# A change to a kernel

A Trainium2 kernel in raw Bass. Each change is traced through the code before it is run; then its result is given, and at the end why.

## The inputs

From the reference program:

~~~python
D_MODEL = 2048
BATCH = 1
SEQ = 512
DEPTH = 1
DEC_BATCH = 1
DEC_SEQ = 32
PAST_LEN = 512
CHUNK = 64
CONV_DIM = D_MODEL // 2
CONV_WIDTH = 31
GLA_HEADS = 4
GLA_DK = D_MODEL // 16
GLA_DV = D_MODEL // 8
GLA_RANK = 16
GLA_TAU = 16.0
QK_DIM = GLA_HEADS * GLA_DK
V_DIM = GLA_HEADS * GLA_DV
IN_COLS = 2 * CONV_DIM + 2 * QK_DIM + 2 * V_DIM + GLA_RANK
PEER_HEADS = 8
PEER_NKEYS = 128
PEER_TOPK = 16
PEER_DKEY = 256
PEER_BLOCK = 128
N_EXPERTS = PEER_NKEYS * PEER_NKEYS
LN_EPS = 1e-5
ALPHA = (2.0 * DEPTH) ** 0.25
BETA = (8.0 * DEPTH) ** -0.25
kernel_name = 'hymba_conformer_gla_peer_stream'
_drawn_inputs = setup_inputs
def setup_inputs(seed: int = 0) -> dict:
    key = jax.random.key(seed)
    ks = jax.random.split(key, 24)
    nrm = lambda i, shape, s: jax.random.normal(ks[i], shape, jnp.float32) * s
    dsc = D_MODEL ** -0.5
    w_in = jnp.concatenate([
        nrm(0, (DEPTH, D_MODEL, CONV_DIM), dsc * BETA),
        nrm(1, (DEPTH, D_MODEL, CONV_DIM), dsc),
        nrm(2, (DEPTH, D_MODEL, 2 * QK_DIM), dsc),
        nrm(3, (DEPTH, D_MODEL, V_DIM), dsc * BETA),
        nrm(4, (DEPTH, D_MODEL, V_DIM + GLA_RANK), dsc),
    ], axis=-1)
    return {
        'x_prompt': nrm(5, (BATCH, SEQ, D_MODEL), 1.0),
        'x_sample': nrm(6, (DEC_BATCH, DEC_SEQ, D_MODEL), 1.0),
        'state_conv': nrm(7, (DEPTH, DEC_BATCH, CONV_WIDTH - 1, CONV_DIM), 0.5),
        'state_gla': nrm(8, (DEPTH, DEC_BATCH, GLA_HEADS, GLA_DK, GLA_DV), 0.5),
        'w_in': w_in,
        'conv_w': nrm(9, (DEPTH, CONV_WIDTH, CONV_DIM), CONV_WIDTH ** -0.5),
        'conv_b': nrm(10, (DEPTH, CONV_DIM), 0.02),
        'conv_ln_g': 1.0 + nrm(11, (DEPTH, CONV_DIM), 0.02),
        'conv_ln_b': nrm(12, (DEPTH, CONV_DIM), 0.02),
        'gla_gate_w': nrm(13, (DEPTH, GLA_RANK, QK_DIM), GLA_RANK ** -0.5),
        'gla_gate_b': 1.0 + nrm(14, (DEPTH, QK_DIM), 0.1),
        'gla_norm_g': 1.0 + nrm(15, (DEPTH, V_DIM), 0.02),
        'w_out': nrm(16, (DEPTH, D_MODEL, D_MODEL), dsc * BETA),
        'ln1_g': 1.0 + nrm(17, (DEPTH, D_MODEL), 0.02),
        'ln1_b': nrm(18, (DEPTH, D_MODEL), 0.02),
        'peer_w_query': nrm(19, (DEPTH, D_MODEL, PEER_HEADS * PEER_DKEY), dsc),
        'peer_sub_keys': nrm(20, (DEPTH, PEER_HEADS, 2, PEER_NKEYS, PEER_DKEY // 2), (PEER_DKEY // 2) ** -0.5),
        'peer_u': nrm(21, (DEPTH, N_EXPERTS, D_MODEL), dsc),
        'peer_v': nrm(22, (DEPTH, N_EXPERTS, D_MODEL), BETA),
        'ln2_g': 1.0 + nrm(23, (DEPTH, D_MODEL), 0.02),
        'ln2_b': jax.random.normal(jax.random.fold_in(key, 99), (DEPTH, D_MODEL), jnp.float32) * 0.02,
    }
def setup_inputs(seed=0):
    import zlib
    import numpy as np
    out = dict(_drawn_inputs(seed))
    spreads = {}
    factors = {'conv_ln_g': 3.089,
     'conv_ln_b': 3.152,
     'gla_norm_g': 3.164,
     'ln2_g': 2.882,
     'ln2_b': 2.846}
    for name, (base, spread) in spreads.items():
        noise = np.random.default_rng([zlib.crc32(name.encode()), seed]).standard_normal(out[name].shape)
        drawn = base * np.exp(spread * noise) if base else spread * noise
        out[name] = __import__('jax').numpy.asarray(drawn.astype(out[name].dtype))
    for name, factor in factors.items():
        out[name] = (out[name] * factor).astype(out[name].dtype)
    return out
~~~

## The kernel

This version passes the check below. Parts that the changes do not touch are left out, as marked.

~~~python
from contextlib import ExitStack
import numpy as np
import concourse.bass as bass
from concourse import mybir
from concourse.alu_op_type import AluOpType as ALU
F32 = mybir.dt.float32
F32R = mybir.dt.float32r
BF16 = mybir.dt.bfloat16
U32 = mybir.dt.uint32
I32 = mybir.dt.int32
ACT = mybir.ActivationFunctionType
AX = mybir.AxisListType.X
P = 128
TP, TS = 512, 32
T = TP + TS
TH = T // 2
D = 2048
KT = D // P
CONV, CW = 1024, 31
CT = CONV // P
NPAD = CW - 1
EXT = NPAD + TP + NPAD + TS
YL = EXT - NPAD
HEADS, DK, DV, RANK = 4, 128, 256, 16
TAU = 16.0
CH = 64
NC = TP // CH
# ... lines 28 to 64 left out
class Counts:
    def __init__(self, eng):
        self.eng, self.base, self.loops = eng, {}, []
    def value(self, sem):
# ... lines 69 to 76 left out
    def done(self, ins, sem):
        self.inc(ins, sem)
        self.eng.wait_ge(sem, self.value(sem))
    def lag(self, ins, sem):
        self.inc(ins, sem)
        v = self.value(sem)
# ... lines 83 to 92 left out
        self.before = dict(self.c.base)
# ... lines 94 to 103 left out
def program(nc, xT, w_in, w_f, w_out, w_q, u_t, v_t, conv_state, conv_w, conv_vec, gla_state,
# ... lines 105 to 107 left out
    with ctx:
# ... lines 109 to 111 left out
        def sem(name):
            return ctx.enter_context(nc.semaphore(name))
# ... lines 114 to 120 left out
        xh = at("xh", [P, KT, T], F32R, X0)
        xl = at("xl", [P, KT, T], F32R, X1)
# ... lines 123 to 140 left out
        state = at("state", [P, NC + 1, DV], F32, M1)
        kdN = at("kdN", [CH, NC + 1, P], F32, M1 + 9216)
# ... lines 143 to 148 left out
        vN = at("vN", [CH, NC + 1, DV], F32, S0 + 6016)
        scT = at("scT", [CH, NC + 1, CH], F32, S0 + 15232)
        dist1 = at("dist1", [P, T], F32, S0 + 17536)
        s_new = at("s_new", [P, DV], F32, S0 + 19712)
        cwt = at("cwt", [P, CT, CW], F32, S0 + 20768)
        dist = [dist0, dist1]
        stmp = at("stmp", [CH, NC + 1, CH], F32, M1 + 9216)
        hf = at("hf", [P, CT, T], F32, M1 + CT * ROW)
        E0 = M0 + CT * ROW
        ext = at("ext", [P, 2, EXT], F32, E0)
# ... lines 159 to 161 left out
        cst = at("cst", [P, CT, NPAD], F32, E1)
        cpo = at("cpo", [P, 2, CT, NPAD], F32, E1 + CT * NPAD * 4)
        assert E1 + 3 * CT * NPAD * 4 <= M0 + 14 * ROW
# ... lines 165 to 220 left out
        assert M0 + 4 * ROW <= HG and HG + EG * ROWD <= M0 + 4 * ROW + 2 * HK * TH * 4
# ... lines 222 to 231 left out
        XT = HK * TH * 4
        t1h, t1l, t2h = [at(n, [P, HK, TH], F32R, M0 + 4 * ROW + j * XT) for j, n in enumerate(("t1h", "t1l", "t2h"))]
        t2l, t4h, t4l = [at(n, [P, HK, TH], F32R, M1 + j * XT) for j, n in enumerate(("t2l", "t4h", "t4l"))]
        xt_raw = at("xt_raw", [P, HK, TH], F32, M1 + 3 * XT)
        wraw2 = at("wraw2", [P, KT, P], F32, M1 + 3 * XT)
        assert 4 * ROW + 3 * XT == KT * ROW and 4 * XT == KT * ROW
        ps = ctx.enter_context(nc.psum_tensor("ps", [P, 8, 512], F32))
        x_in = [sem(f"x_in{i}") for i in range(4)]
        consts_in, wf_in, keys_in = sem("consts_in"), sem("wf_in"), sem("sub_keys_in")
        w_in_s = [sem("w_slot0_in"), sem("w_slot1_in")]
        whi, wlo = sem("w_hi_split"), sem("w_lo_split")
        mm = sem("tile_mm_done")
        x_hi, x_lo = sem("x_hi_split"), sem("x_lo_split")
        f_mm, f_out, z_out, ones_set = sem("f_mm"), sem("f_out"), sem("z_out"), sem("ones_set")
        dve, act = sem("dve_step"), sem("act_step")
        gz_mm, soft, gz_ra, gz_rd = sem("gate_mm"), sem("softplus"), sem("gate_read_act"), sem("gate_read_dve")
        vt_mm, vt_out, kt_mm, kt_out = sem("v_turned"), sem("v_out"), sem("k_turned"), sem("k_out")
        dist_s, decay_s, qke, sc_mm, sc_out = (
            sem("distances"), sem("decays"), sem("qk_decayed"), sem("score_mm"), sem("score_out"))
        qb_s, kd_s, p_mm, p_out, o_mm, o_out, rs_mm, head_out = (
# ... lines 252 to 257 stand in the diff
            sem("conv_square_used"), sem("conv_stored"),
            sem("conv_sums"), sem("conv_mean_mm"), sem("conv_stats_moved"), sem("conv_normed"),
            sem("conv_silu"), sem("mix_hi"), sem("head_mix_ready"),
            sem("conv_mix_ready"))
        tap_s, hf_st, hf_in = sem("conv_tap"), sem("head_stored"), sem("heads_back")
        yf_in = [sem("conv_back0"), sem("conv_back1")]
        r_s, rsq_s, rsq_u, rst_s, rmean_mm, x2n_s, x2a_s, x2h_s, x2_s, sc_set = (
            sem("residual_ready"), sem("residual_square"), sem("residual_square_used"), sem("norm1_sums"),
            sem("norm1_mean_mm"), sem("x2_normed"), sem("x2_scaled"), sem("x2_hi"), sem("x2_ready"),
            sem("score_pad_set"))
        inv_s, root_s = sem("inverse_variance"), sem("inverse_deviation")
        q_out, s_mm, s_out, topk_s, gd_s, ge_s, picks_s = (
            sem("q_out"), sem("key_scores"), sem("key_scores_out"), sem("head_picked"), sem("gate_diff"),
            sem("gate_exp"), sem("picks_ready"))
        zero_set, g_zero, g_ids, g_put, pk_s = (
            sem("zeros_set"), sem("g_cleared"), sem("g_indices"), sem("g_scattered"), sem("rest_packed"))
        h_st = [sem("h_stored0"), sem("h_stored1")]
# ... lines 275 to 306 left out
        NZ, NCV, NO, NQ = 6 * HEADS, 2 * CT, KT, 2 * PH
        A_OUT, A_Q, A_U = NZ + NCV, NZ + NCV + NO, NZ + NCV + NO + NQ
        BLK = 10
        assert BLK * HEADS == A_OUT and 2 * HEADS == CT
        A_V = A_U + KU
        D0 = A_V
        halves = [slice(h * TH, (h + 1) * TH) for h in range(2)]
        e_state, e_sample = NPAD + TP, NPAD + TP + NPAD
        LAST = HEADS - 1
        def n_conv(c):
            return A_OUT - 4 if c == CT - 1 else BLK * (c // 2) + 2 * (c % 2)
        def n_head(h, j):
            return BLK * h + 4 + j - (2 if h == LAST and j < 4 else 0)
        chunks = [(c, c * CH, CH) for c in range(NC)] + [(NC, TP, TS)]
        def parts(a):
            return a.rearrange("p (h t) -> p h t", h=2)
        def zr(u):
# ... lines 324 to 329 stand in the diff
        TURN = 2
        def f(ap):
            return ap.bitcast(F32)
        def raw(t, half):
            w = (wraw[:, 1], wraw[:, 0], wraw2[:])[t % 3]
            return w[:, half * HK:(half + 1) * HK]
        def op_part(w, q):
            return w[:, q // 2, (q % 2) * HK:(q % 2 + 1) * HK]
        def x_part(a, c, h):
            return a[:, c * HK:(c + 1) * HK, halves[h]]
        op_temp = ps[:, 6:8, :].rearrange("p b (k c) -> p (b k) c", c=P)
        def op_src(kind, i):
            return {1: lambda: raw(2 * i, 0), 2: lambda: raw(2 * i, 1), 3: lambda: raw(2 * i, 1),
                    4: lambda: raw(2 * i + 1, 1), 5: lambda: op_temp, 6: lambda: op_temp,
                    7: lambda: raw(2 * i + 1, 0)}[kind]()
        def bank(kind):
            return ps[:, {1: 4, 6: 4, 2: 1, 4: 2, 3: 2, 5: 3, 7: 5}[kind], 0:TH]
# ... lines 347 to 350 left out
        def _(sp):
            def load(dst, src, s):
                sp.dma_start(dst, src).then_inc(s, 16)
            def tile(src, u):
                load(wraw[:, u], src, w_in_s[u])
# ... lines 356 to 363 left out
            for dst, src in ((ident, ident_in), (iota, iota_in), (cvec, conv_vec), (gb, gate_b), (ng, norm_g),
                             (lvec, ln_vec), (masks, masks_in), (gw, gate_w), (cwt, conv_w)):
                load(dst[:], src, consts_in)
            def stream(src, n0, i0, i1):
                s = pairs(src)
# ... lines 369 to 372 left out
            i_last = BLK * LAST // 2
# ... lines 374 to 405 left out
            for t in range(2 * NP):
                if t < 2:
                    sp.wait_ge(wlo, A_U + KU - t)
                elif t == 2:
# ... lines 410 to 461 left out
            def v_group_in(g, last=False):
                for m in range(EG):
# ... lines 464 to 467 left out
                    elif m < 6:
                        h_pair(g + 1, m - 2)
                    elif not last:
# ... lines 471 to 482 left out
        def _(pool):
            nc.gpsimd.memset(ones[:], 1.0).then_inc(ones_set, 1)
            def lo(n, u, freed):
# ... lines 486 to 488 left out
                for k in range(0, KT, 4):
                    part = slice(k, k + 4)
                    ins = nc.gpsimd.tensor_tensor(wl[:, u, part], wraw[:, u, part], f(wh[:, u, part]), ALU.subtract)
# ... lines 492 to 506 left out
            for k in range(KT):
                pool.wait_ge(x2h_s, k + 1)
                nc.gpsimd.tensor_tensor(xl[:, k], x2t[k % NX][:], f(xh[:, k]), ALU.subtract).then_inc(x2_s, 1)
# ... lines 510 to 524 left out
            for b in range(NB):
                to, fr = slice(b * TS, (b + 1) * TS), slice(b * XSLOTS, (b + 1) * XSLOTS)
                for dst, src in ((x_ids, r_ids), (x_hid, r_hid), (x_gate, r_gate)):
                    nc.gpsimd.dma_start(dst[to], src[:, fr]).then_inc(pk_s, 16)
            pool.wait_ge(g_zero, 16 * 2 * NG)
            pool.wait_ge(pk_s, 16 * 3 * NB)
            def put(idx, gate):
                nc.gpsimd.indirect_dma_start(
                    g_elem, bass.IndirectOffsetOnAxis(ap=idx, axis=0), gate, None,
# ... lines 534 to 558 left out
        def _(pe):
            mat = nc.tensor.matmul
            def job(u, n, ah, al, out, waits, first_k=None, ks=range(KT), begin=True, end=True, split=None):
                if begin:
                    s, v = split or (wlo, n + 1)
                    pe.wait_ge(s, v)
                    for s, v in waits:
                        pe.wait_ge(s, v)
                for k in ks:
                    if first_k:
                        first_k(k)
                    for w, m in ((wh, ah), (wh, al), (wl, ah)):
                        for h in range(2):
                            ins = mat(out[:, h], w[:, u, k], m[:, k, halves[h]],
                                      start=(begin and k == ks[0] and w is wh and m is ah),
                                      stop=(end and k == ks[-1] and w is wl))
                if end:
                    ins.then_inc(mm, 1)
            pe.wait_ge(wf_in, 16)
            for k in range(KT):
                if k % 4 == 0:
                    pe.wait_ge(x_in[k // 4], 16)
                for h in range(2):
                    ins = mat(ps[0:RANK, 4 + h, 0:TH], wf_raw[:, k], x_raw[:, k, halves[h]],
                              start=(k == 0), stop=(k == KT - 1))
            ins.then_inc(f_mm, 1)
            def mean_mm(s1, s2, b, wait, value, done):
                pe.wait_ge(wait, value)
                for j, s in enumerate((s1, s2)):
                    for i in range(2):
                        ins = mat(ps[:, b + 2 * j + i, 0:TH], ones[:], s[:, halves[i]], start=True, stop=True)
                ins.then_inc(done, 1)
            def conv_waits(c, gate):
# ... lines 592 to 598 stand in the diff
                if h == LAST:
                    if i < 8:
                        head_job(h, 4 + i // 4, ks=range(4 * q, 4 * q + 4), begin=(q == 0), end=(q == 3))
                    return
# ... lines 603 to 616 stand in the diff
                    c, gate = CT - 1, j - 4
                    job(gate, n_conv(c) + gate, xh, xl, zr(gate), conv_waits(c, gate),
                        ks=range(8 * q, 8 * q + 8), begin=(q == 0), end=(q == 1))
                    return
                head_job(h, j, ks=range(8 * q, 8 * q + 8), begin=(q == 0), end=(q == 1))
            def gates(h):
                pe.wait_ge(f_out, 1)
                pe.wait_ge(consts_in, 16 * 9)
                if h:
                    pe.wait_ge(inv_s, h)
                for i in range(2):
                    ins = mat(ps[:, 4 + i, 0:TH], gw[:, h], flr[:, halves[i]], start=True, stop=True)
                ins.then_inc(gz_mm, 1)
            def gla(h):
                if h < LAST:
                    gates(h)
                    head_job(h, 1)
                vg_pieces(h, 0)
                for l in range(7):
# ... lines 636 to 644 left out
                    for c, t0, n in chunks:
                        if c == NC and l == 0:
                            continue
                        bank, col = (b, c * CH) if c < NC else (b + 1, 0)
# ... lines 649 to 652 left out
                pe.wait_ge(z_out, 6 * h + 4)
                pe.wait_ge(sc_out, 7 * h + 7)
                for c in range(NC):
                    for v in range(2):
                        col = (c % 2) * DV + v * P
# ... lines 658 to 660 left out
                conv_piece(h, 0)
                pe.wait_ge(vt_out, 2 * h + 1)
                for v in range(2):
                    ins = nc.tensor.transpose(ps[0:TS, 4, v * P:v * P + P], z[:, 2 + v, TP:T], ident[:])
                ins.then_inc(vt_mm, 1)
                conv_piece(h, 1)
                pe.wait_ge(kd_s, h + 1)
                pe.wait_ge(vt_out, 2 * h + 2)
                for c, t0, n in chunks:
                    ins = nc.tensor.transpose(ps[0:n, 4 + c // 4, (c % 4) * P:(c % 4) * P + P],
                                              ke[0][:, t0:t0 + n], ident[:])
                ins.then_inc(kt_mm, 1)
                conv_piece(h, 2)
                pe.wait_ge(kt_out, h + 1)
                for c in range(NC):
                    ins = mat(ps[:, 4 + c // 2, (c % 2) * DV:(c % 2 + 1) * DV], kdN[:, c], vN[:, c],
# ... lines 677 to 683 stand in the diff
                pe.wait_ge(p_out, 2 * h + 2)
                def o_ps(v, c, t0, n):
                    return ps[:, 4 + v, t0:t0 + n] if c < NC else ps[:, 6, v * TS:(v + 1) * TS]
                def o_scores(v):
                    for c, t0, n in chunks:
                        mat(o_ps(v, c, t0, n), vN[0:n, c, v * P:(v + 1) * P], scT[0:n, c, 0:n],
                            start=(c == 0 or (c == NC and v == 0)), stop=False)
                def o_states(v):
                    for c, t0, n in chunks[1:]:
                        ins = mat(o_ps(v, c, t0, n), state[:, c % NC, v * P:(v + 1) * P], qe[1][:, t0:t0 + n],
                                  start=False, stop=(c == NC - 1 or (c == NC and v == 1)))
                    return ins
                o_scores(0)
                conv_piece(h, 5)
                o_scores(1)
                o_states(0)
                conv_piece(h, 6)
                ins = o_states(1)
                ins.then_inc(o_mm, 1)
                conv_piece(h, 7)
                pe.wait_ge(o_out, h + 1)
                for i in range(2):
                    for v in range(2):
                        ins = mat(ps[:, 4 + i, 0:TH], ones[:], ke[v][:, halves[i]], start=(v == 0), stop=(v == 1))
                ins.then_inc(rs_mm, 1)
                if h == LAST:
                    pe.wait_ge(z_out, NZ)
                    mean_mm(csum1, csum2, 0, cst_s, 1, cmean_mm)
                for i in range(8, 16):
                    if h + 1 == LAST and i == 12:
                        gates(LAST)
                    conv_piece(h, i)
            pe.wait_ge(x_lo, 4)
# ... lines 717 to 723 stand in the diff
                gla(h)
            def w_out_k(k):
                if k >= CT:
                    pe.wait_ge(mix_s, 1 + (k >= 12))
                else:
                    pe.wait_ge(mixc_s, k + 1)
            for u in range(2):
                job(u, A_OUT + u, mh, ml, zr(u), [(stat_s, 1)], w_out_k, ks=range(CT, KT), end=False)
            for k in range(CT - 4):
                for u in range(2):
                    job(u, A_OUT + u, mh, ml, zr(u), [], w_out_k, ks=range(k, k + 1), begin=False, end=False)
            for u in range(2):
                job(u, A_OUT + u, mh, ml, zr(u), [], w_out_k, ks=range(CT - 4, CT), begin=False)
            with pe.Fori(1, NO // 2) as i:
                for u in range(2):
                    job(u, i * 2 + (A_OUT + u), mh, ml, zr(u), [(r_s, i * 2 + (u - 1))])
# ... lines 740 to 742 left out
            def q_job(u, n):
                job(u, n + A_Q, xh, xl, zr(u), [(q_out, n - 1)])
# ... lines 745 to 753 left out
            for k in range(KT - 6):
                for u in range(2):
                    job(u, A_Q + u, xh, xl, zr(u), [(r_s, NO)], x2_k, ks=range(k, k + 1), begin=(k == 0), end=False)
            for u in range(2):
                job(u, A_Q + u, xh, xl, zr(u), [], x2_k, ks=range(KT - 6, KT), begin=False)
# ... lines 759 to 767 left out
            with pe.Fori(0, KU // 4) as i:
                for w in range(4):
                    n = i * 4 + w
                    job(w % 2, n + A_U, xh, xl, zr(w % 2), [(h_out, n + 1)])
# ... lines 772 to 781 left out
            def pair(i, first=False):
                n = [n_op(kind, 0) + 1 if first else i * 7 + j for j, kind in enumerate((1, 2, 4, 5, 6, 3, 7))]
                product(1, n[0], [] if first else [(blk_sum, i * 7 - 6)],
                        x_part(xh, 0, 0), x_part(xl, 0, 0), op_slot(1, 0))
                product(2, n[1], [(h_out, KU + 1)] if first else [(blk_sum, i * 7 - 5)],
                        x_part(xh, 1, 0), x_part(xl, 1, 0), op_slot(2, 0))
# ... lines 788 to 793 left out
                product(3, n[5], [] if first else [(blk_sum, i * 7)],
                        x_part(xh, 1, 1), x_part(xl, 1, 1), op_slot(3, 0))
                product(7, n[6], [(xt_lo, 4)] if first else [],
                        x_part(xh, 0, 1), x_part(xl, 0, 1), op_slot(7, 0))
# ... lines 798 to 863 left out
        def _(a):
            C = Counts(a)
            go = nc.scalar.activation
            def hi(n, u, freed):
# ... lines 868 to 870 left out
                go(wh[:, u], wraw[:, u], ACT.Copy).then_inc(whi, 1)
            a.sem_inc(h_out, 2)
            for i in range(4):
                a.wait_ge(x_in[i], 16)
                go(xh[:, 4 * i:4 * i + 4], x_raw[:, 4 * i:4 * i + 4], ACT.Copy).then_inc(x_hi, 1)
# ... lines 876 to 878 left out
            go(parts(flr[:]), ps[0:RANK, 4:6, 0:TH], ACT.Copy).then_inc(f_out, 1)
# ... lines 880 to 883 left out
            def root_to_psum(buf, n):
                a.wait_ge(inv_s, n + 1)
                go(yr(1), parts(buf[:]), ACT.Sqrt).then_inc(root_s, 1)
            def gla_state_in(h):
                a.dma_start(state[:, 0], gla_state[:, h]).then_inc(gs_in, 16)
# ... lines 889 to 891 left out
            def conv_value(c):
                n = n_conv(c)
                a.wait_ge(mm, n + 1)
                hi(n + 2, 0, None)
            def conv_gate(c):
                n, e = n_conv(c) + 1, c % 2
# ... lines 898 to 900 left out
                go(ext[:, e, NPAD:NPAD + TH], ps[:, 2, 0:TH], ACT.Sigmoid)
                go(ext[:, e, NPAD + TH:e_state], ps[:, 3, 0:TP - TH], ACT.Sigmoid)
                go(ext[:, e, e_sample:EXT], ps[:, 3, TP - TH:TH], ACT.Sigmoid).then_inc(sg_s, 1)
                hi(n + 2, 1, None)
            def conv_square(c):
                a.wait_ge(yf_s, c + 1)
                a.dma_start(yf_dram[c], yfb[:, c % 2]).then_inc(yf_st, 16)
                if c:
                    a.wait_ge(csq_u, c)
                go(csq[:], yfb[:, c % 2], ACT.Square).then_inc(csq_s, 1)
            for c in range(2):
                conv_value(c)
                conv_gate(c)
            def evict(h, j):
                n = n_head(h, j)
                a.wait_ge(mm, n + 1)
                if h:
# ... lines 918 to 924 stand in the diff
                a.wait_ge(dist_s, 7 * h + l + 1)
                n = TP if l == 0 else T
                go(dist[l % 2][:, 0:n], dist[l % 2][:, 0:n], ACT.Exp, scale=1.0 / TAU).then_inc(decay_s, 1)
            def gla(h):
                nxt = 2 * h + 2 if h + 1 < HEADS else None
                if h:
                    a.wait_ge(head_out, h)
                    a.dma_start(hf_dram[:, 2 * h - 2:2 * h], z[:, 2:4]).then_inc(hf_st, 16)
                evict(h, 0)
                a.wait_ge(gz_mm, h + 1)
                C.done(go(parts(qe[0][:]), yr(0), ACT.Abs, bias=gb[:, h:h + 1]), gz_ra)
                C.done(go(qe[0][:], qe[0][:], ACT.Exp, scale=-1.0), act)
# ... lines 937 to 945 stand in the diff
                decay(h, 4)
                evict(h, 3)
                decay(h, 5)
                a.wait_ge(sc_mm, 7 * h + 5)
                go(qe[0][:], bcum[:], ACT.Exp, scale=1.0 / TAU).then_inc(decay_s, 1)
                if nxt:
                    evict(h, 4)
                else:
                    conv_value(CT - 1)
                a.wait_ge(dist_s, 7 * h + 7)
                go(dist[0][:], dist[0][:], ACT.Exp, scale=1.0 / TAU).then_inc(decay_s, 1)
                if nxt:
                    evict(h, 5)
                else:
                    conv_gate(CT - 1)
                a.wait_ge(vt_mm, 2 * h + 1)
                go(vN[:, 0:NC].rearrange("p (b c) v -> p b (c v)", c=2), ps[0:CH, 4:8, :], ACT.Copy).then_inc(vt_out, 1)
                a.wait_ge(vt_mm, 2 * h + 2)
                go(vN[0:TS, NC], ps[0:TS, 4, 0:DV], ACT.Copy).then_inc(vt_out, 1)
                a.wait_ge(kt_mm, h + 1)
                go(kdN[:, 0:NC].rearrange("p (b c) v -> p b (c v)", c=4), ps[0:CH, 4:6, :], ACT.Copy)
                go(kdN[0:TS, NC], ps[0:TS, 6, 0:P], ACT.Copy).then_inc(kt_out, 1)
                if nxt:
                    conv_value(nxt)
                else:
                    evict(h, 4)
                a.wait_ge(p_out, 2 * h + 2)
                a.dma_start(gla_p[:, h], state[:, NC]).then_inc(st_out, 16)
# ... lines 974 to 981 left out
                for v in range(2):
                    go(z[:, 2 + v, 0:TP], ps[:, 4 + v, :], ACT.Copy)
                    go(ke[v][:, 0:TP], ps[:, 4 + v, :], ACT.Square)
                go(z[:, 2:4, TP:T], ps[:, 6, 0:2 * TS].rearrange("p (v t) -> p v t", v=2), ACT.Copy)
                for v in range(2):
                    ins = go(ke[v][:, TP:T], ps[:, 6, v * TS:(v + 1) * TS], ACT.Square)
                ins.then_inc(o_out, 1)
                if not nxt:
                    conv_square(CT - 1)
                    evict(h, 5)
# ... lines 992 to 995 left out
                    for i in range(2):
                        r = slice(i * CT // 2, (i + 1) * CT // 2)
# ... lines 998 to 1010 left out
            for i in range(2):
                if i:
                    root(sum2, HEADS)
                go(mh[:, CT + 4 * i:CT + 4 * i + 4], hf[:, 4 * i:4 * i + 4], ACT.Copy).then_inc(mixh_s, 1)
            for c in range(CT + 1):
                if c < CT:
                    a.wait_ge(ycn_s, c + 1)
                    go(yf[:, c], yf[:, c], ACT.Silu, scale=cvec[:, 1, c:c + 1],
                       bias=cvec[:, 2, c:c + 1]).then_inc(ysilu_s, 1)
                if c:
                    a.wait_ge(ysilu_s, c)
                    go(mh[:, c - 1], yf[:, c - 1], ACT.Copy).then_inc(mixh_s, 1)
# ... lines 1023 to 1035 left out
            for k in range(KT + 1):
# ... lines 1037 to 1040 left out
                if k:
                    a.wait_ge(x2a_s, k)
                    go(xh[:, k - 1], x2t[(k - 1) % NX][:], ACT.Copy).then_inc(x2h_s, 1)
            a.wait_ge(sc_set, 1)
            def q_evict(u, n, hi_next):
# ... lines 1046 to 1048 left out
                go(parts(qT[:, u]), zr(u), ACT.Copy).then_inc(q_out, 1)
                if hi_next:
                    hi(n + (A_Q + 2), u, None)
            def score_evict(n, slot, first=False):
# ... lines 1053 to 1055 left out
                go(sc[:, slot, 0:4].rearrange("p q k -> p (q k)"), ps[:, 4 + 2 * (slot % 2), :], ACT.Copy)
                go(sc[0:TS, slot, 4], ps[0:TS, 5 + 2 * (slot % 2), 0:P], ACT.Copy).then_inc(s_out, 1)
# ... lines 1058 to 1069 left out
            def u_tile(n, w, first):
# ... lines 1071 to 1073 left out
                C.done(go(parts(hb[:, w // 2, w % 2]), zr(w % 2), ACT.Gelu), h_out)
# ... lines 1075 to 1078 left out
            def x_sum_hi(to, n):
                a.wait_ge(xt_s, n)
                go(to, xt_raw[:], ACT.Copy).then_inc(xt_hi, 1)
            def op_round(kind, i):
# ... lines 1083 to 1092 left out
                go(op_part(wh, q), op_src(kind, i), ACT.Copy).then_inc(op_hi, 1)
# ... lines 1094 to 1120 left out
            x_sum_hi(x_part(xh, 0, 1), 4)
            for i in range(NP):
# ... lines 1123 to 1125 left out
                go(hblk(i, 0, 0), bank(1), ACT.Copy).then_inc(part_s, 1)
# ... lines 1127 to 1138 left out
            for e in range(EG):
                a.wait_ge(wp_s, e + 1)
                go(Wh[0][:, e], wt[e % 2][:], ACT.Copy).then_inc(wh_s, 1)
# ... lines 1142 to 1145 left out
            def w_round(g, v, es):
                for e in es:
                    a.wait_ge(wp_s, g * EG + (EG + e + 1))
                    go(Wh[v][:, e], wt[e % 2][:], ACT.Copy).then_inc(wh_s, 1)
# ... lines 1150 to 1183 left out
        def _(v_):
            C = Counts(v_)
            tt_, ts_, stt_, cp = (nc.vector.tensor_tensor, nc.vector.tensor_scalar,
# ... lines 1187 to 1193 left out
            for i in range(4):
                s = slice(4 * i, 4 * i + 4)
                v_.wait_ge(x_hi, i + 1)
                C.inc(tt_(xl[:, s], x_raw[:, s], f(xh[:, s]), ALU.subtract), x_lo)
# ... lines 1198 to 1200 left out
            nc.vector.memset(keep[:, 0:TP:CH], 0.0)
            nc.vector.memset(keep[:, TP:TP + 1], 0.0)
            C.done(nc.vector.memset(scT[:], 0.0), dve)
            v_.wait_ge(consts_in, 16 * 9)
            def blocks(ap, l):
                m = LEVELS[l]
                n = (TP if m == CH // 2 else T) // (2 * m)
                return ap[:, 0:n * 2 * m].rearrange("p (n two m) -> p n two m", two=2, m=m), n, m
            def gla(h):
                q, k, c1 = z[:, 0], z[:, 1], 2 * h + (h < LAST)
                if h == LAST:
                    conv_rows(c1)
                    conv_taps(c1, 0, 4)
                v_.wait_ge(gz_ra, h + 1)
                C.done(ts_(parts(bcum[:]), yr(0), gb[:, h:h + 1], 0.0, ALU.add, ALU.min), gz_rd)
                if h < LAST:
                    conv_add_square(c1 - 1)
                    conv_rows(c1)
                    conv_taps(c1, 0, 4)
# ... lines 1220 to 1228 left out
                def take_scores(l):
                    v_.wait_ge(sc_mm, 7 * h + l + 1)
                    b = 4 + 2 * (l % 2)
                    m8 = masks[:, l:l + 1].to_broadcast([CH, NC, CH])
                    src = ps[0:CH, b, :].rearrange("p (c t) -> p c t", c=NC)
                    if l == 0:
                        C.done(tt_(scT[:, 0:NC], src, m8, ALU.mult), sc_out)
                        return
                    tt_(stmp[:, 0:NC], src, m8, ALU.mult)
                    dst = scT if l == 1 else stmp
                    C.done(tt_(dst[0:TS, NC, 0:TS], ps[0:TS, b + 1, 0:TS], masks[0:TS, l, 0:TS], ALU.mult), sc_out)
                    ins = tt_(scT[:, 0:NC], scT[:, 0:NC], stmp[:, 0:NC], ALU.add)
                    if l > 1:
                        ins = tt_(scT[0:TS, NC, 0:TS], scT[0:TS, NC, 0:TS], stmp[0:TS, NC, 0:TS], ALU.add)
                    C.done(ins, dve)
                distances(0)
                conv_taps(c1, 4, 6)
# ... lines 1246 to 1252 stand in the diff
                    if l == 0:
                        v_.wait_ge(z_out, 6 * h + 2)
                    n = TP if l == 0 else T
                    tt_(qe[l % 2][:, 0:n], q[:, 0:n], dist[l % 2][:, 0:n], ALU.mult)
                    C.done(tt_(ke[l % 2][:, 0:n], k[:, 0:n], dist[l % 2][:, 0:n], ALU.mult), qke)
                end = bcum[:, 0:TP].rearrange("p (c t) -> p c t", c=NC)
                tt_(dist[0][:, 0:TP].rearrange("p (c t) -> p c t", c=NC),
# ... lines 1260 to 1278 stand in the diff
                    conv_taps(CT - 1, 0, 12)
                v_.wait_ge(p_mm, 2 * h + 1)
                v_.wait_ge(st_out, 32 * h)
                C.done(cp(state[:, 1], ps[:, 4, 0:DV]), dve)
                for c in range(1, NC):
# ... lines 1284 to 1290 stand in the diff
                conv_add_square(c1)
                if h == HEADS - 1:
                    conv_taps(CT - 1, 12, CW)
                    conv_end(CT - 1)
                    conv_add_square(CT - 1)
                    v_.sem_inc(cst_s, 1)
                else:
                    glu(c1 + 1)
                v_.wait_ge(rs_mm, h + 1)
                C.done(ts_(parts(qe[0][:]), yr(0), 1.0 / DV, EPS, ALU.mult, ALU.add), dve)
                C.done(nc.vector.reciprocal(qe[0][:], qe[0][:]), inv_s)
                if h == LAST:
                    v_.wait_ge(cmean_mm, 1)
                    variance(CONV, sum1, sum2, sq, zr)
                    v_.sem_inc(stat_s, 1)
                v_.wait_ge(root_s, C.base[inv_s.name])
                for v in range(2):
                    C.done(stt_(z[:, 2 + v], z[:, 2 + v], ng[:, 2 * h + v:2 * h + v + 1], qe[0][:],
                                ALU.mult, ALU.mult), dve)
                v_.wait_ge(z_out, 6 * h + 6)
                for v in range(2):
                    j = 2 * h + v
                    to = hf[:, j] if h == HEADS - 1 else z[:, 2 + v]
                    C.done(tt_(to, z[:, 2 + v], z[:, 4 + v], ALU.mult), head_out if v else dve)
            def glu(c):
# ... lines 1316 to 1326 stand in the diff
                cp(cpo[:, 0, c], ext[:, e, TP:TP + NPAD])
                C.done(cp(cpo[:, 1, c], ext[:, e, EXT - NPAD:EXT]), dve)
            def conv_taps(c, w0, w1):
                for w in range(w0, w1):
                    y_, rows, tap = yb[w % 2], ext[:, c % 2, w:w + YL], cwt[:, c, w:w + 1]
                    if w == 0:
                        ins = ts_(y_[:], rows, tap, cvec[:, 0, c:c + 1], ALU.mult, ALU.add)
                    elif w == 1:
                        ins = ts_(y_[:], rows, tap, None, ALU.mult)
                    else:
                        ins = stt_(y_[:], rows, tap, y_[:], ALU.mult, ALU.add)
                    C.lag(ins, tap_s)
            def conv_end(c):
                e = c % 2
                if c and c % 2 == 0:
                    v_.wait_ge(yf_st, 16 * c)
                v_.wait_ge(tap_s, C.value(tap_s))
                tt_(yfb[:, e, 0:TP], yb[0][:, 0:TP], yb[1][:, 0:TP], ALU.add)
                C.done(tt_(yfb[:, e, TP:T], yb[0][:, e_state:YL], yb[1][:, e_state:YL], ALU.add), yf_s)
# ... lines 1346 to 1349 left out
            def variance(n, s1, s2, t, sums):
                C.done(ts_(parts(s1[:]), sums(0), 1.0 / n, None, ALU.mult), dve)
                C.done(tt_(t[:], s1[:], s1[:], ALU.mult), dve)
                C.done(stt_(parts(s2[:]), sums(1), 1.0 / n, parts(t[:]), ALU.mult, ALU.subtract), dve)
# ... lines 1354 to 1359 left out
            for e in range(2):
                nc.vector.memset(ext[:, e, 0:NPAD], 0.0)
# ... lines 1362 to 1364 left out
            for h in range(HEADS):
                if h < LAST:
                    conv_rows(2 * h)
                    conv_taps(2 * h, 0, CW // 2)
                    glu(2 * h + 1)
                    conv_taps(2 * h, CW // 2, CW)
# ... lines 1371 to 1373 left out
            def mix_lo(i):
                r = slice(CT + 4 * i, CT + 4 * i + 4)
# ... lines 1376 to 1380 left out
            for c in range(0, CT, 2):
# ... lines 1382 to 1384 left out
                v_.wait_ge(dve, C.value(dve))
# ... lines 1386 to 1392 left out
            with C.loop(NO // 2, {dve: 4, r_s: 2, rsq_u: 2}) as i:
                for u in range(2):
                    n = bass.ds(i * 2 + u, 1)
                    v_.wait_ge(mm, i * 2 + (A_OUT + u + 1))
                    C.done(stt_(parts(one(r1[:, n])), parts(one(f(xh[:, n]))), ALPHA, zr(u), ALU.mult, ALU.add), dve)
                    C.done(stt_(one(r1[:, n]), one(f(xl[:, n])), ALPHA, one(r1[:, n]), ALU.mult, ALU.add), r_s)
# ... lines 1399 to 1404 left out
            norm_stats(D, sum1, sum2, tmp[0], yr)
            v_.wait_ge(g_zero, 16 * 2 * NG)
            for k0 in range(0, KT, 2):
                for k in (k0, k0 + 1):
# ... lines 1409 to 1411 left out
                    C.inc(stt_(parts(x2t[k % NX][:]), yr(0), -1.0 / D, parts(r1[:, k]), ALU.mult, ALU.add), dve)
                for k in (k0, k0 + 1):
                    v_.wait_ge(dve, C.value(dve) - (k == k0))
                    C.inc(tt_(parts(x2t[k % NX][:]), parts(x2t[k % NX][:]), yr(1), ALU.mult), x2n_s)
# ... lines 1416 to 1432 left out
            for h in range(PH):
# ... lines 1434 to 1436 left out
                C.done(cp(sif[:], si[:]), dve)
# ... lines 1438 to 1441 left out
                cp(picks[:, 0, :, h], bs[:])
                ts_(pab[:, 0], pos[:], 4, None, ALU.logical_shift_right)
                C.done(ts_(pab[:, 1], pos[:], 15, None, ALU.bitwise_and), dve)
                C.done(cp(pabf[:], pab[:]), dve)
# ... lines 1446 to 1453 left out
            C.done(cp(gsum[:], g2[:, :, 0]), dve)
# ... lines 1455 to 1469 left out
            x_sum((xb(xh, 0, 1), xb(xh, 0, 0)), ((xb(xl, 0, 1), ALU.add), (xb(xl, 0, 0), ALU.subtract)), 1)
            x_sum_lo(t1l[:], t1h[:], 1)
            x_sum((xb(xh, 1, 1), xt_raw[:]), ((xb(xl, 1, 1), ALU.add),), 2)
            x_sum_lo(t2l[:], t2h[:], 2)
            x_sum((xb(xh, 1, 0), xt_raw[:]), ((xb(xl, 1, 0), ALU.add),), 3)
            x_sum_lo(t4l[:], t4h[:], 3)
            x_sum((xb(xh, 1, 1), xb(xh, 0, 1)), ((xb(xl, 1, 1), ALU.add), (xb(xl, 0, 1), ALU.subtract)), 4)
# ... lines 1477 to 1484 left out
            cp(s_gate[:], sparse(0))
            C.done(stt_(s_w[:], sparse(1), float(P), sparse(2), ALU.mult, ALU.add), dve)
            cp(s_ids[:], s_w[:])
            C.done(ts_(s_h[:], s_w[:], float(SD), s_tok[:], ALU.mult, ALU.add), dve)
            C.done(ts_(s_h[:], s_h[:], float(TS), None, ALU.add), dve)
            C.done(cp(s_hid[:], s_h[:]), dve)
# ... lines 1491 to 1493 left out
            cp(r_ids[:], r_f[:])
            C.done(ts_(r_f[:], r_f[:], float(SD), s_tok[0:TS], ALU.mult, ALU.add), dve)
            C.done(cp(r_hid[:], r_f[:]), dve)
# ... lines 1497 to 1502 left out
            C.done(cp(g_idx[:], flat(1)), dve)
            C.done(ts_(g_idx[:], g_idx[:], EG - 1, None, ALU.bitwise_and), dve)
            C.done(cp(g_col[0][:], g_idx[:]), dve)
# ... lines 1506 to 1511 left out
            for tt in G_TILES:
                ins = cp(g_idx[:, tt], g_col[1][:, tt])
# ... lines 1514 to 1530 left out
            def block(kind, i, to, src):
# ... lines 1532 to 1534 left out
                C.done(tt_(hblk(i, *to), hblk(i, *src), bank(kind), ALU.add), blk_sum)
# ... lines 1536 to 1539 left out
            x_sum_lo(x_part(xl, 0, 1), x_part(xh, 0, 1), 4)
# ... lines 1541 to 1579 left out
            def add_y(n, d):
# ... lines 1581 to 1589 left out
                elif n < EG:
# ... lines 1591 to 1598 left out
            def slot(s):
                if s % HB == 0:
                    v_.wait_ge(sh_in[s // HB], 16 * HB)
                    if s < SLOTS:
                        b = slice(s, s + HB)
# ... lines 1604 to 1674 left out
            norm_stats(D, fsum1, fsum2, fsq[0], yr)
            for k in range(KT):
                if k not in POOL_K:
                    a_ = parts(acc[:, k])
                    C.done(stt_(a_, yr(0), -1.0 / D, a_, ALU.mult, ALU.add), dve)
                    C.inc(tt_(a_, a_, yr(1), ALU.mult), n2_dve)
# ... lines 1681 to 1689 left out
def kernel(x_prompt, x_sample, state_conv, state_gla, w_in, conv_w, conv_b, conv_ln_g, conv_ln_b,
# ... lines 1691 to 1695 left out
    QK, V = HEADS * DK, HEADS * DV
    o = np.cumsum([0, CONV, CONV, QK, QK, V, V])
    part = {n: _tiles(w_in[:, o[i]:o[i + 1]], P) for i, n in enumerate(["val", "gate", "q", "k", "v", "g"])}
    order = []
    for h in range(HEADS):
        for c in (2 * h, 2 * h + 1):
            order += [part["val"][c], part["gate"][c]]
        order += [part["q"][h], part["k"][h], part["v"][2 * h], part["v"][2 * h + 1],
                  part["g"][2 * h], part["g"][2 * h + 1]]
# ... lines 1705 to 1707 left out
    ins = {
# ... lines 1709 to 1715 left out
        "conv_state": np.ascontiguousarray(np.asarray(state_conv)[0, 0].T.reshape(CT, P, NPAD).transpose(1, 0, 2)),
        "conv_w": np.ascontiguousarray(np.asarray(conv_w)[0].T.reshape(CT, P, CW).transpose(1, 0, 2)),
# ... lines 1718 to 1729 left out
    outs = {"y": (P, KT, T), "conv_p": (P, CT, NPAD), "conv_s": (P, CT, NPAD),
            "gla_p": (P, HEADS, DV), "gla_s": (P, HEADS, DV)}
# ... lines 1732 to 1741 left out
    def rows(a):
        return np.ascontiguousarray(np.asarray(a).transpose(2, 1, 0).reshape(1, 1, NPAD, CONV))
    def states(a):
        return np.ascontiguousarray(np.asarray(a).transpose(1, 0, 2))[None, None]
    return (np.ascontiguousarray(y[None, :TP]), np.ascontiguousarray(y[None, TP:]),
            rows(r["out_conv_p"]), states(r["out_gla_p"]), rows(r["out_conv_s"]), states(r["out_gla_s"]))
~~~

## The check

Each version is built for the chip and then run in the instruction-level simulator with its race detector on. The run must end, and the outputs must be finite and agree with the reference within bounds. A version can fail by a data race, a semaphore race, a deadlock, NaN or inf, wrong values, a read of memory that it has not written, or a refusal by the build. The simulator fills memory that was never written with NaN and refuses most reads of bytes that still belong to an earlier tile.

## Change 1, to the kernel above

~~~diff
--- before.py
+++ after.py
@@ -252,6 +252,7 @@
             sem("q_from_start"), sem("k_to_end"), sem("kv_mm"), sem("states"), sem("o_mm"), sem("o_out"),
             sem("rms_mm"), sem("head_done"))
         gs_in, st_out = sem("gla_state_in"), sem("gla_state_out")
+        p_first = sem("first_state_moved")
         cst_in, cst_out = sem("conv_state_in"), sem("conv_state_out")
         sg_s, glu_s, yf_s, csq_s, csq_u, yf_st, cst_s, cmean_mm, stat_s, ycn_s, ysilu_s, mixh_s, mix_s, mixc_s = (
             sem("gate_sigmoid"), sem("glu_done"), sem("conv_done"), sem("conv_square"),
@@ -324,6 +325,10 @@
             return ps[:, 2 * u:2 * u + 2, 0:TH]
         def yr(u):
             return ps[:, 4 + 2 * u:6 + 2 * u, 0:TH]
+        def value_ps(c):
+            return yr(1) if c % 2 and c < CT - 1 else zr(0)
+        def q_ps(h):
+            return yr(1) if h == LAST else zr(0)
         def yd(u, d):
             return ps[:, 4 + 2 * u + d, 0:TD]
         KEEP = {0: 0, 1: 1, 2: 3}
@@ -592,7 +597,7 @@
                 if c == CT - 1:
                     return [(z_out, 6 * LAST + 3 + gate)]
                 if c % 2:
-                    return [(sg_s if gate else glu_s, c)]
+                    return [(sg_s, c)] if gate else []
                 return [(z_out, 3 * c if gate else 3 * c - 1)] if c else []
             def conv_piece(h, i):
                 c, gate, q = 2 * h + 2 + i // 8, i // 4 % 2, i % 4
@@ -603,14 +608,20 @@
                 if c == CT - 1:
                     head_job(LAST, gate, ks=range(4 * q, 4 * q + 4), begin=(q == 0), end=(q == 3))
                     return
-                job(gate, n_conv(c) + gate, xh, xl, zr(gate), conv_waits(c, gate),
+                job(gate, n_conv(c) + gate, xh, xl, zr(1) if gate else value_ps(c), conv_waits(c, gate),
                     ks=range(4 * q, 4 * q + 4), begin=(q == 0), end=(q == 3))
             def head_job(h, j, **part):
-                if h == LAST and j not in (2, 3):
-                    w = [((glu_s, sg_s)[j % 2], CT - 1 if j < 2 else CT)]
+                if j == 0:
+                    w = [] if h == LAST else [(glu_s, 2 * h + 1)]
+                elif j == 1:
+                    w = [(sg_s, CT - 1 if h == LAST else 2 * h + 2)]
+                elif h == LAST and j == 2:
+                    w = [(glu_s, CT - 1)]
+                elif h == LAST and j >= 4:
+                    w = [((glu_s, sg_s)[j % 2], CT)]
                 else:
-                    w = [(z_out, 6 * h + j - 1)] if j >= 2 else [((glu_s, sg_s)[j], 2 * h + 2)]
-                job(j % 2, n_head(h, j), xh, xl, zr(j % 2), w, **part)
+                    w = [(z_out, 6 * h + j - 1)]
+                job(j % 2, n_head(h, j), xh, xl, zr(j % 2) if j else q_ps(h), w, **part)
             def vg_pieces(h, i):
                 j, q = 2 + i // 2, i % 2
                 if h == LAST and j >= 4:
@@ -677,7 +688,7 @@
                               start=True, stop=True)
                 ins.then_inc(p_mm, 1)
                 conv_piece(h, 3)
-                pe.wait_ge(p_out, 2 * h + 1)
+                pe.wait_ge(p_first, h + 1)
                 mat(ps[:, 4, 0:DV], kdN[0:TS, NC], vN[0:TS, NC], start=True, stop=True).then_inc(p_mm, 1)
                 conv_piece(h, 4)
                 pe.wait_ge(qb_s, h + 1)
@@ -717,7 +728,7 @@
             pe.wait_ge(ones_set, 1)
             for c in range(2):
                 for gate in range(2):
-                    job(gate, n_conv(c) + gate, xh, xl, zr(gate), conv_waits(c, gate))
+                    job(gate, n_conv(c) + gate, xh, xl, zr(1) if gate else value_ps(c), conv_waits(c, gate))
             for h in range(HEADS):
                 if h < LAST:
                     head_job(h, 0)
@@ -918,7 +929,7 @@
                     a.wait_ge(head_out, h)
                 if h and j == 2:
                     a.wait_ge(hf_st, 16 * h)
-                go(parts(z[:, j]), zr(j % 2), ACT.Silu if j >= 4 else ACT.Copy,
+                go(parts(z[:, j]), zr(j % 2) if j else q_ps(h), ACT.Silu if j >= 4 else ACT.Copy,
                    scale=DK ** -0.5 if j == 0 else 1.0).then_inc(z_out, 1)
                 hi(n + 2, j % 2, n + 1)
             def decay(h, l):
@@ -937,9 +948,9 @@
                 go(qe[0][:], qe[0][:], ACT.Ln, bias=1.0).then_inc(soft, 1)
                 if nxt:
                     conv_square(2 * h)
+                evict(h, 1)
                 decay(h, 0)
                 decay(h, 1)
-                evict(h, 1)
                 decay(h, 2)
                 evict(h, 2)
                 decay(h, 3)
@@ -1246,7 +1257,8 @@
                 for l in range(6):
                     if l < 5:
                         distances(l + 1)
-                    conv_taps(c1, 6 + 2 * l, 8 + 2 * l)
+                    if l:
+                        conv_taps(c1, 4 + 2 * l, 6 + 2 * l)
                     v_.wait_ge(decay_s, 8 * h + l + 1)
                     if l >= 2:
                         take_scores(l - 2)
@@ -1260,19 +1272,20 @@
                     end[:, :, CH - 1:CH].to_broadcast([P, NC, CH]), end, ALU.subtract)
                 C.done(tt_(dist[0][:, TP:T], bcum[:, T - 1:T].to_broadcast([P, TS]), bcum[:, TP:T], ALU.subtract),
                        dist_s)
+                conv_taps(c1, 16, 18)
+                take_scores(4)
                 conv_taps(c1, 18, 20)
-                take_scores(4)
-                conv_taps(c1, 20, 22)
                 take_scores(5)
                 v_.wait_ge(decay_s, 8 * h + 7)
                 C.done(tt_(qe[1][:], q, qe[0][:], ALU.mult), qb_s)
-                conv_taps(c1, 22, 24)
+                conv_taps(c1, 20, 22)
                 take_scores(6)
                 v_.wait_ge(decay_s, 8 * h + 8)
                 C.done(tt_(ke[0][:], k, dist[0][:], ALU.mult), kd_s)
-                conv_taps(c1, 24, CW)
+                conv_taps(c1, 22, 27)
                 if h == LAST:
                     glu(CT - 1)
+                conv_taps(c1, 27, CW)
                 conv_end(c1)
                 if h == LAST:
                     conv_rows(CT - 1)
@@ -1284,7 +1297,7 @@
                     e = c * CH + CH - 1
                     C.done(stt_(state[:, c + 1], state[:, c], qe[0][:, e:e + 1],
                                 ps[:, 4 + c // 2, (c % 2) * DV:(c % 2 + 1) * DV], ALU.mult, ALU.add),
-                           p_out if c == NC - 1 else dve)
+                           p_out if c == NC - 1 else p_first if c == 1 else dve)
                 v_.wait_ge(gs_in, 16 * (h + 1))
                 v_.wait_ge(p_mm, 2 * h + 2)
                 C.done(stt_(s_new[:], state[:, 0], qe[0][:, T - 1:T], ps[:, 4, 0:DV], ALU.mult, ALU.add), p_out)
@@ -1316,11 +1329,12 @@
                 e = c % 2
                 v_.wait_ge(mm, n_conv(c) + 1)
                 v_.wait_ge(sg_s, c + 1)
-                for r, src in ((slice(NPAD, NPAD + TH), ps[:, 0, 0:TH]),
-                               (slice(NPAD + TH, e_state), ps[:, 1, 0:TP - TH])):
+                value = value_ps(c)
+                for r, src in ((slice(NPAD, NPAD + TH), value[:, 0]),
+                               (slice(NPAD + TH, e_state), value[:, 1, 0:TP - TH])):
                     tt_(ext[:, e, r], src, ext[:, e, r], ALU.mult)
                 r = slice(e_sample, EXT)
-                C.done(tt_(ext[:, e, r], ps[:, 1, TP - TH:TH], ext[:, e, r], ALU.mult), glu_s)
+                C.done(tt_(ext[:, e, r], value[:, 1, TP - TH:TH], ext[:, e, r], ALU.mult), glu_s)
             def conv_rows(c):
                 e = c % 2
                 C.done(cp(ext[:, e, e_state:e_sample], cst[:, c]), dve)
~~~

### Trace

1. Hunks in order.
- New semaphore `p_first`.
- `value_ps(c)`: banks 6,7 for c = 1, 3, 5, else banks 0,1. `q_ps(h)`: banks 6,7 for h = 3, else 0,1.
- `conv_waits`: odd value jobs lose the `glu_s` wait.
- `conv_piece`: value jobs write `value_ps(c)`.
- `head_job`: new waits per j; j = 0 writes `q_ps(h)`.
- TensorE's sample matmul into bank 4 waits `p_first` in place of `p_out`.
- Opening conv jobs use `value_ps(c)`.
- `evict` reads `q_ps(h)` for j = 0.
- `evict(h, 1)` moves ahead of `decay(h, 0)`.
- VectorE tap ranges move later (two hunks).
- The c = 1 state step increments `p_first` in place of `dve`.
- `glu` reads `value_ps(c)`.

2. Taps. Ranges are 0–4, 4–6, then l = 1..5 give 6–8 up to 14–16, then 16–18, 18–20, 20–22, 22–27, 27–31. Each of the 31 taps runs once, ascending. For h = 3, `glu(7)` now precedes taps 27–31 of c1 = 6: it writes `ext[:, 1]` and the taps read `ext[:, 0]`, so they are disjoint.

3. `p_first`. Bank 4 is read by `cp(state[:, 1], ps[:, 4, 0:DV])` and by c = 1 (`4 + 1 // 2` = 4, columns 256:512); c = 2..7 read banks 5, 5, 6, 6, 7, 7. One increment per head meets `wait_ge(p_first, h + 1)`, after both bank 4 reads. The sample matmul then overlaps only reads of banks 5–7. `o_scores` still stands behind `pe.wait_ge(p_out, 2 * h + 2)`. `C.done` waits on its own semaphore, so the state chain stays ordered.

4. Odd value writes into banks 6,7, against earlier readers. For h = 0, 1, `conv_piece(h, 8..11)` has c = 2h+3 (3, 5), gate 0. It follows `pe.wait_ge(o_out, h + 1)`, whose increment sits on the last bank 6 `Square`. The bank 6 `Copy` before it carries no increment; the Trainium skill (PSUM — Partial Sum Buffer) calls ScalarE's and VectorE's queues strict FIFO. VectorE's state reads of banks 6,7 are behind `p_out` 2h+2, scores behind `sc_out`, `vN` and `kdN` copies behind `vt_out` and `kt_out`. For h = 2, i = 8..11 gives c = 7, so `head_job(3, 0)` writes the same banks at the same place, with the same cover. For c = 1 at the start, nothing printed has read banks 6,7; the `f` product uses 4,5. `root_to_psum` writes `yr(1)`; its callers are left out, and the printed `yr(1)` readers belong to the later norms.

5. Is the value read out of banks 6,7 before TensorE reuses them? The next writer is the score matmul: `take_scores` shows `b = 4 + 2 * (l % 2)`, so l = 1 of head h+1 writes banks 6,7. VectorE runs `glu(2h+1)` before `gla(h)` for h = 0, 1, 2 (`glu(2 * h + 1)` in the head loop), and it also prints `glu(c1 + 1)` inside `gla(h)` with c1 + 1 = 2h+2. So glu order is 0, 1 | 2, 3 | 4, 5 | 6, then 7 in `gla(3)`. `glu(2h+1)` ends in `C.done(..., glu_s)` before VectorE enters `gla(h)` and produces `qke`. The score matmul's waits (lines 636–644) are left out; `qe[l % 2]`, `ke[l % 2]` are signalled by `qke`, written after that glu. The order passes through VectorE's own wait on `glu_s`.

6. The same for q of head 3. `evict(3, 0)` reads banks 6,7 and raises `z_out` to 19; VectorE waits `z_out >= 6h+2` = 20 before the first `qke`. Score l = 1 comes after that.

7. Banks 0,1 under the new waits.
- `head_job(h, 0)`, h < 3, waits `glu_s >= 2h+1`: glu(2h) done, the last reader of banks 0,1, since value 2h+1 went to 6,7. For h = 0: value 0, then `glu_s >= 1`.
- j = 2, h < 3: `z_out >= 6h+1`, which is `evict(h, 0)`, unchanged.
- h = 3: value 6 lands in banks 0,1 in `conv_piece(2, 0..3)`, q goes to 6,7, and j = 2 is the next writer. It waits `glu_s >= 7`, glu(6), the seventh glu. VectorE reaches it in `gla(2)` after `sg_s >= 7`, which does not depend on head 3.
- c = 7: value in `zr(0)` waits `z_out >= 21`, `evict(3, 2)`. j = 4 waits `glu_s >= 8`.
- Even value c = 2: `z_out >= 5`, `evict(0, 4)`, unchanged.

8. Banks 2,3. j = 1 waits `sg_s >= 2h+2` (7 for h = 3), j = 3 for h = 3 waits `z_out >= 20`, j = 5 waits `sg_s >= 8`. These equal the old values.

9. What else did the dropped `glu_s` waits order? Old odd value job c waited glu(c−1); the following `conv_gate(c)` writes `ext[:, 1]`, last read by the taps of c−2. Head h: c1 = 2h+1, `conv_end(c1)` precedes `glu(2h+2)` on VectorE, so the old wait covered it. Now the gate job of c = 2h+3 follows `p_out >= 2h+2` on TensorE, and VectorE raises `p_out` after `conv_end(c1)`, which waits `tap_s`. ScalarE's sigmoid follows `mm` of that job (lines 898–900 left out). `ext[:, 1]` stays ordered. For c = 7: `ext[:, 1]` was last read by conv 5 in `gla(2)`, long before. For even c = 2h+2, `ext[:, 0]` taps finish before `gla(h)`. For c = 1 at the start, ScalarE's sigmoid writes from `NPAD` on, apart from the memset range `0:NPAD`.

10. `z[:, 0]` and `z[:, 1]`: `evict` keeps `a.wait_ge(head_out, h)`, so the earlier q job does not overwrite the previous head's q.

11. Moved `evict(h, 1)`. It waits `mm >= n_head(h, 1) + 1`. TensorE issues `gates(h)` then `head_job(h, 1)`, which needs `wlo` and `sg_s`. `hi` for that tile was issued in `conv_gate(2h+1)`, earlier on ScalarE. For h = 3 the job ran in `conv_piece(2, 12..15)`. No `decay_s` feeds it, so no cycle forms. `z_out` still counts j = 0, 1, 2 in order. Its `hi(n + 2, 1, ...)` follows `mm` of job n, the last reader of `wh[:, 1]`.

12. `gates(3)` at i = 12 writes banks 4,5 behind `inv_s >= 3`. That wait comes after glu(6) and the `yr(0)` read on VectorE, as before. Bank 4 read by `s_new` is closed by `p_out` 2h+2.

13. PSUM flags and legality. Each job sets `start` once per bank. No other matmul with `start` touches banks 6,7 between pieces q = 0..3 of i = 8..11. `glu` takes one PSUM input, `value[:, 0]`, shape [128, 272], and `value[:, 1, 0:240]`, matching the `ext` slices.

14. Weighing. No printed line leaves an access unordered, and no wait cycle appears. The riskiest new access is the l = 1 score matmul over banks 6,7 against `glu(2h+1)`. It is closed by `C.done(..., glu_s)` ahead of `qke`, though TensorE's wait is left out. The forecast is a pass, with a bank 6,7 race as the residual risk.

Verdict before the run: it passes the check (chance of passing: 82 in 100).

### Result

The version passed the check. It also gave the right result on a Trainium2 chip.

## Why change 1 passed

A near version failed with a data race:

~~~text
PsumBankConflict: PSUM bank conflict (core 0): PE WRITE(ps) and the earlier DVE READ(ps) both use PSUM bank 4, partitions 0-31, and nothing orders them: the earlier instruction is DVE instruction #150 and engine PE is only synchronized with DVE instructions through #149.
[cut]
~~~

From that version to this one:

~~~diff
--- before.py
+++ after.py
@@ -1293,10 +1293,10 @@
                 v_.wait_ge(p_mm, 2 * h + 1)
                 v_.wait_ge(st_out, 32 * h)
-                C.done(cp(state[:, 1], ps[:, 4, 0:DV]), p_first)
+                C.done(cp(state[:, 1], ps[:, 4, 0:DV]), dve)
                 for c in range(1, NC):
                     e = c * CH + CH - 1
                     C.done(stt_(state[:, c + 1], state[:, c], qe[0][:, e:e + 1],
                                 ps[:, 4 + c // 2, (c % 2) * DV:(c % 2 + 1) * DV], ALU.mult, ALU.add),
-                           p_out if c == NC - 1 else dve)
+                           p_out if c == NC - 1 else p_first if c == 1 else dve)
                 v_.wait_ge(gs_in, 16 * (h + 1))
                 v_.wait_ge(p_mm, 2 * h + 2)
~~~

The tightest spot is the sample matmul `mat(ps[:, 4, 0:DV], kdN[0:TS, NC], vN[0:TS, NC], ...)`, which now waits on `p_first` and no longer on `p_out`. Between its waits for `p_mm` at 2h+1 and at 2h+2, VectorE reads bank 4 twice. `cp(state[:, 1], ps[:, 4, 0:DV])` reads columns 0:256. The c = 1 state step reads bank `4 + 1 // 2` = 4, columns 256:512. Steps c = 2..7 read banks 5, 5, 6, 6, 7, 7.

The deciding rule is in the Trainium skill (PSUM — Partial Sum Buffer): two engines are kept apart by bank and quadrant, and disjoint columns of one bank still collide.

The near version put `p_first` on the `cp`. That orders the bytes the matmul overwrites but leaves the c = 1 read of the same bank open. Its message fits: PE WRITE against DVE READ in bank 4, with PE synchronized through #149 and the read at #150, one instruction later. These are likely the `cp` and the c = 1 step; the message does not name them.

This version uses `p_first if c == 1`, so `pe.wait_ge(p_first, h + 1)` passes only after both bank 4 reads. In the kernel before the change, `pe.wait_ge(p_out, 2 * h + 1)` covered them, since `p_out` rose at c = 7. The near version on a chip: not run.

The trace in hindsight. Step 3 decided it: `p_first` rises at c = 1, after both bank 4 reads. 

Step 14 ranked the l = 1 score matmul over banks 6,7 as the riskiest access; the near version broke at bank 4 instead.

Steps 4, 5, 6 and 9 rested on left-out lines: the callers of `root_to_psum`, the score matmul's waits, and the waits in `conv_gate`. Step 5's glu order also leaned on calls that are left out. The race detector's pass settles these doubts for the simulated run: banks 6,7 and `ext[:, 1]` raised no conflict.

To carry over. When a TensorE wait before a PSUM write is moved to an earlier increment, list every access to that bank by another engine, other columns included, and check that the increment sits on the last one, on a later compute instruction of that engine, or behind a wait or an explicit drain that covers it.
